# A change to a kernel

A Trainium2 kernel in raw Bass. Each change is traced through the code before it is run; then its result is given, and at the end why.

## The inputs

From the reference program:

~~~python
D_MODEL = 1024
BATCH = 1
SEQ = 256
DEPTH = 2
D_MIX = D_MODEL
CONV_CH = D_MIX // 4
CONV_WIDTH = 31
MLA_HEADS = 6
MLA_NOPE = 64
MLA_ROPE = 32
MLA_V = 64
MLA_Q_RANK = 256
MLA_KV_RANK = 128
DIFF_HEADS = 6
DIFF_HD = 32
DIFF_V = 2 * DIFF_HD
IN_COLS = 2 * CONV_CH + MLA_Q_RANK + MLA_KV_RANK + MLA_ROPE + 3 * DIFF_HEADS * DIFF_V
D_FF = 2816
N_EXPERTS = 8
TOP_K = 2
N_DENSE = (DEPTH + 1) // 2
N_MOE = DEPTH // 2
Q_BLOCK = 128
ROPE_THETA = 10000.0
RMS_EPS = 1e-6
LN_EPS = 1e-5
kernel_name = 'hybrid_conv_mla_diffattn_moe'
_drawn_inputs = setup_inputs
def setup_inputs(seed: int = 0) -> dict:
    key = jax.random.key(seed)
    ks = list(jax.random.split(key, 32))
    def nrm(shape, scale):
        return scale * jax.random.normal(ks.pop(), shape, jnp.float32)
    def gain(shape):
        return 1.0 + nrm(shape, 0.02)
    D, C, L = D_MODEL, CONV_CH, DEPTH
    return {
        'x': nrm((BATCH, SEQ, D), 1.0),
        'attn_norm': gain((L, D)),
        'w_in': nrm((L, D, IN_COLS), D ** -0.5),
        'b_glu': nrm((L, 2 * C), 0.02),
        'w_dw': nrm((L, CONV_WIDTH, C), CONV_WIDTH ** -0.5),
        'b_dw': nrm((L, C), 0.02),
        'conv_ln_g': gain((L, C)),
        'conv_ln_b': nrm((L, C), 0.02),
        'w_pw': nrm((L, C, C), C ** -0.5),
        'b_pw': nrm((L, C), 0.02),
        'q_norm': gain((L, MLA_Q_RANK)),
        'w_uq': nrm((L, MLA_Q_RANK, MLA_HEADS * (MLA_NOPE + MLA_ROPE)), MLA_Q_RANK ** -0.5),
        'kv_norm': gain((L, MLA_KV_RANK)),
        'w_ukv': nrm((L, MLA_KV_RANK, MLA_HEADS * (MLA_NOPE + MLA_V)), MLA_KV_RANK ** -0.5),
        'lambda_q1': nrm((L, DIFF_HD), 0.1),
        'lambda_k1': nrm((L, DIFF_HD), 0.1),
        'lambda_q2': nrm((L, DIFF_HD), 0.1),
        'lambda_k2': nrm((L, DIFF_HD), 0.1),
        'diff_subln': gain((L, DIFF_V)),
        'w_out': nrm((L, D_MIX, D), D_MIX ** -0.5),
        'ffn_norm': gain((L, D)),
        'w_gate_dense': nrm((N_DENSE, D, D_FF), D ** -0.5),
        'w_up_dense': nrm((N_DENSE, D, D_FF), D ** -0.5),
        'w_down_dense': nrm((N_DENSE, D_FF, D), D_FF ** -0.5),
        'w_router': nrm((N_MOE, D, N_EXPERTS), D ** -0.5),
        'w_gate_exp': nrm((N_MOE, N_EXPERTS, D, D_FF), D ** -0.5),
        'w_up_exp': nrm((N_MOE, N_EXPERTS, D, D_FF), D ** -0.5),
        'w_down_exp': nrm((N_MOE, N_EXPERTS, D_FF, D), D_FF ** -0.5),
        'final_norm': gain((D,)),
    }
def setup_inputs(seed=0):
    import zlib
    import numpy as np
    out = dict(_drawn_inputs(seed))
    spreads = {}
    factors = {'b_glu': 3.384,
     'conv_ln_g': 3.262,
     'conv_ln_b': 9.226,
     'q_norm': 8.0,
     'kv_norm': 7.732,
     'final_norm': 26.765,
     'b_pw': 6.217,
     'diff_subln': 4.838,
     'ffn_norm': 3.218}
    for name, (base, spread) in spreads.items():
        noise = np.random.default_rng([zlib.crc32(name.encode()), seed]).standard_normal(out[name].shape)
        drawn = base * np.exp(spread * noise) if base else spread * noise
        out[name] = __import__('jax').numpy.asarray(drawn.astype(out[name].dtype))
    for name, factor in factors.items():
        out[name] = (out[name] * factor).astype(out[name].dtype)
    return out
~~~

## The kernel

This version passes the check below. Parts that the changes do not touch are left out, as marked.

~~~python
import math
from contextlib import ExitStack
import numpy as np
import concourse.bass as bass
from concourse import mybir
ALU = mybir.AluOpType
ACT = mybir.ActivationFunctionType
AX = mybir.AxisListType
F32 = mybir.dt.float32
F32R = mybir.dt.float32r
I32 = mybir.dt.int32
U32 = mybir.dt.uint32
P = 128
D = 1024
T = 256
TT = T // P
KT = D // P
LAYERS = 2
CONV = 256
TAPS = 31
NOPE, ROPE, MV = 64, 32, 64
QR, KR = 256, 128
HEADS = 6
QD = NOPE + ROPE
KVD = NOPE + MV
HD, DV = 32, 64
FF = 2816
NE = 8
RMS_EPS, LN_EPS = 1e-6, 1e-5
# ... lines 30 to 36 left out
IN_PIECES = [(0, 256), (256, 256), (C_CQ, 256), (C_CKV, KR + ROPE), (C_DQ, 256), (C_DQ + 256, 256),
             (C_DQ + 512, 256), (C_DV, 192), (C_DV + 192, 192)]
NIN = len(IN_PIECES)
NOUT = 4
FC = 256
NCH = FF // FC
# ... lines 43 to 45 left out
NA = 2 * (NIN + NOUT) + NFF
# ... lines 47 to 50 left out
MID = 16
OD_STEPS = 7
MID_BANK = [0, 1, 2, 3, 0, 1, 2, 3, 0, 1, 2, 3, 0, 7, 7, 7]
MID_ACT = {0: 1, 1: 2, 2: 3, 3: 4, 5: 5, 6: 6, 7: 7, 8: 8, 9: 9}
ACT_MID_STEPS = 10
DVE_MID_STEPS = 15
MID_DVE = {4: 5, 10: 8, 11: 11, 12: 14}
UNITS = 3 * HEADS
# ... lines 59 to 68 left out
SETUP_V = 5 + 2 * LAYERS + HEADS
def ff_order():
    order = [("G", 0), ("U", 0)]
    for c in range(1, NCH):
# ... lines 73 to 78 stand in the diff
K_IOTA = K_U + P
K_R = K_IOTA + P
K_END1 = K_R + QD
# ... lines 82 to 108 left out
def build(nc, a, out):
    with ExitStack() as ctx:
# ... lines 111 to 113 left out
        def sem(name):
            return ctx.enter_context(nc.semaphore(name))
        bank = [ctx.enter_context(nc.psum_tensor(f"bank{i}", [P, 512], F32)) for i in range(8)]
# ... lines 117 to 121 left out
        hT_hi = sb("hT_hi", [P, KT, T], F32R)
        hT_lo = sb("hT_lo", [P, KT, T], F32R)
        consts = sb("consts", [P, K_END1])
# ... lines 125 to 127 left out
        ss = sb("ss", [P, TT])
        ms = sb("ms", [P, TT])
        rstd = sb("rstd", [P, TT])
        half_neg = sb("half_neg", [P, 2 * HEADS])
# ... lines 132 to 140 left out
        w_ukv = sb("w_ukv", [P, HEADS * KVD])
        tabs = sb("tabs", [P, K_END2])
        bias = sb("bias", [P, HEADS, 3 * P])
        vec_rows = sb("vec_rows", [V_END, P])
# ... lines 145 to 155 left out
        ckv = sb("ckv", [P, T])
        kr = sb("kr", [QD, T])
# ... lines 158 to 163 left out
        rot = sb("rot", [QD, 2, T])
        k_m = sb("k_m", [QD, HEADS, T])
        v_m = sb("v_m", [P, TT, HEADS * MV])
# ... lines 167 to 188 left out
        d_hi = sb("d_hi", [P, 2, 2, T], F32R)
        d_lo = sb("d_lo", [P, 2, 2, T], F32R)
# ... lines 191 to 232 left out
        y_lo = hT_lo[:, 4:8, :].rearrange("p a b -> p (a b)")
        ident = consts[:, K_ID:K_ID + P]
        upper = consts[:, K_U:K_U + P]
        iota = consts[:, K_IOTA:K_IOTA + P]
        rotate = consts[0:QD, K_R:K_R + QD]
        mask = tabs[:, K_MASK:K_MASK + 3 * P]
# ... lines 239 to 245 stand in the diff
        raw_in = [sem(f"raw_in{s}") for s in range(RAW_M)]
        gfin_in = sem("gfin_in")
        out_sent = sem("out_sent")
# ... lines 249 to 255 left out
        sumsq = sem("sumsq")
        ms_ready = sem("ms_ready")
        rstd_ready = sem("rstd_ready")
        xn_ready = sem("xn_ready")
        hT_mm = sem("hT_mm")
        hThi_done = sem("hThi_done")
        hTlo_done = sem("hTlo_done")
        proj_evac = sem("proj_evac")
        mid_mm = sem("mid_mm")
        mid_act = sem("mid_act")
        mid_dve = sem("mid_dve")
# ... lines 267 to 276 left out
        o_read = sem("o_read")
        od_step = sem("od_step")
        od_act = sem("od_act")
        od_pow = sem("od_pow")
# ... lines 281 to 286 stand in the diff
        act_t = sem("act_t")
        act_hi = sem("act_hi")
# ... lines 289 to 324 left out
        def out_done(l):
            return LAYER_PIECE0[l] + NIN + NOUT
        def dense_done(kind, c):
            return LAYER_PIECE0[0] + NIN + NOUT + ORDER.index((kind, c)) + 1
        def expert_done(i, kind, c):
            return NA + ORDER.index((kind, c)) + 1 + i * NFF
        def transposed_after(kind, c):
            if kind == "G" and c >= 1:
                return c - 1
            if kind == "D" and c == NCH - 2:
                return NCH - 1
            return None
        trunk_width = {}
        for l in range(LAYERS):
            for p in range(NIN):
# ... lines 340 to 346 stand in the diff
                t, s, _ = raw_slot(n)
                sp.dma_start(view(t), src).then_inc(s, 16)
            def load_small(l):
                sp.dma_start(w_pw[:], a["w_pw"][l].rearrange("(k p) n -> p k n", p=P)).then_inc(small_in, 16)
                sp.dma_start(w_uq[:], a["w_uq"][l].rearrange("(k p) n -> p k n", p=P)).then_inc(small_in, 16)
                sp.dma_start(w_ukv[:], a["w_ukv"][l]).then_inc(small_in, 16)
            for l in range(LAYERS):
                n0 = LAYER_PIECE0[l]
                for p, (c0, cn) in enumerate(IN_PIECES):
                    load(n0 + p, a["w_in"][l][:, c0:c0 + cn].rearrange("(k p) n -> p k n", p=P),
                         lambda t, p=p: in_piece_view(t, p))
# ... lines 358 to 364 stand in the diff
                    load_small(1)
                    for j, (kind, c) in enumerate(ORDER):
                        load(n0 + NIN + NOUT + j,
                             ff_src(a["w_gate_dense"][0], a["w_up_dense"][0], a["w_down_dense"][0], kind, c),
                             lambda t, kind=kind: ff_view(t, kind))
            def expert_loads(e, i, first):
                for j, (kind, c) in enumerate(ORDER):
                    if first and j < RAW_A:
                        sp.wait_ge(lo_ready, max(n for n in range(NA) if n % RAW_A == j) + 1)
                    elif first and j < RAW_M:
                        sp.wait_ge(x_upd, 12)
                    else:
                        sp.wait_ge(lo_ready, NA + j - RAW_M + 1 + i * NFF)
                    t, s, _ = expert_slot(i, j)
# ... lines 379 to 396 left out
        def _(pool):
# ... lines 398 to 408 left out
            nc.gpsimd.memset(half_neg[:], -0.5).then_inc(const_set, 1)
            nc.gpsimd.memset(eps_rms[:], RMS_EPS).then_inc(const_set, 1)
# ... lines 411 to 418 stand in the diff
                    pool.wait_ge(x_upd, 8)
                    nc.gpsimd.memset(u_pad[:], 0.0).then_inc(const_set, 1)
                pool.wait_ge(od_step, OD_STEPS * l + 5)
                nc.gpsimd.tensor_tensor(o_rstd[:].rearrange("p h t -> p (h t)"), o_ms[:].rearrange("p h t -> p (h t)"),
                                        half_neg[:], ALU.pow).then_inc(od_pow, 1)
                if l == LAYERS - 1:
                    pool.wait_ge(x_upd, 12)
                    pool.dma_start(g_bc[:], a["ffn_norm"][l:l + 1, :].broadcast_to([P, D])).then_inc(gfin_in, 16)
# ... lines 427 to 436 left out
        def _(act):
            A = nc.scalar.activation
            def split(n):
                w = trunk_width.get(n, PIECE)
                t, s, v = raw_slot(n)
                act.wait_ge(s, v)
                if n >= SPLIT:
                    act.wait_ge(piece_used, n - SPLIT + 1)
                A(hi_of(n)[:, 0:w], t[:, 0:w], ACT.Copy).then_inc(hi_ready, 1)
            def split_expert(i, j):
                t, s, v = expert_slot(i, j)
# ... lines 448 to 455 stand in the diff
                    if k % 2 == 0:
# ... lines 457 to 471 stand in the diff
            A(vecs[:], bank[4][:, 0:V_END], ACT.Copy).then_inc(setup_a, 1)
            act.wait_ge(setup_a, 1)
            for l in range(LAYERS):
# ... lines 475 to 482 stand in the diff
                split(n0 + 2)
                if l == 0:
                    act.wait_ge(setup_t, 2)
                    A(dw[:], bank[7][:, 0:2 * LAYERS * TAPS].rearrange("p (c w) -> p c w", c=2),
                      ACT.Copy).then_inc(setup_a, 1)
                    act.wait_ge(params_in, 16 * N_PARAMS)
                    A(wr_hi[:], wr[:], ACT.Copy).then_inc(setup_a, 1)
                def mid(g):
                    act.wait_ge(mid_mm, MID * l + g + 1)
                def mid_inc(ins):
                    ins.then_inc(mid_act, 1)
                for p in range(NIN):
# ... lines 495 to 525 left out
                    if p == 4:
                        mid(0)
                        A(rs[:, 0, :], bank[0][:, 0:T], ACT.Ln, scale=1.0 / QR, bias=eps_rms[:])
# ... lines 529 to 546 stand in the diff
                    if 1 <= k <= UNITS:
                        u = k - 1
                        act.wait_ge(s_max, 2 * (UNITS * l + u + 1))
                        if UNITS * l + u >= 2:
                            act.wait_ge(pt_mm, UNITS * l + u - 1)
# ... lines 552 to 555 left out
                    if 2 <= k < UNITS + 2:
                        u = k - 2
                        act.wait_ge(pt_mm, UNITS * l + u + 1)
# ... lines 559 to 573 stand in the diff
                              scale=neg_vecs[:, V_LNG + 2 * l + c:V_LNG + 2 * l + c + 1],
                              bias=neg_vecs[:, V_LNB + 2 * l + c:V_LNB + 2 * l + c + 1])
                            r = A(glu_a[:, c, :], cv[:, 0, c, :], ACT.Identity,
# ... lines 577 to 597 stand in the diff
                    norm_evac(1, V_FFN)
                    split(f0 + 1)
                    for j, (kind, c) in enumerate(ORDER):
                        if j + 2 < NFF:
                            split(f0 + j + 2)
                        if kind == "U":
                            act.wait_ge(piece_used, dense_done("U", c))
# ... lines 605 to 608 left out
                            for f in range(2):
                                act.wait_ge(prod_done, 2 * c + f + 1)
                                if c >= 2:
                                    act.wait_ge(piece_used, dense_done("D", c - 2))
# ... lines 613 to 655 left out
            act.wait_ge(x_upd, XU0 + n_items * 4)
            norm_squares(4)
            act.wait_ge(xn_ready, 5 * TT)
# ... lines 659 to 661 left out
        def _(dve):
            V = nc.vector
            def split(n):
                w = trunk_width.get(n, PIECE)
                dve.wait_ge(hi_ready, n + 1)
                V.tensor_tensor(lo_of(n)[:, 0:w], raw_slot(n)[0][:, 0:w], hi_of(n)[:, 0:w].bitcast(F32),
                                ALU.subtract).then_inc(lo_ready, 1)
            def split_expert(i, j):
                dve.wait_ge(hi_ready, NA + j + 1 + i * NFF)
# ... lines 671 to 681 stand in the diff
                    dve.wait_ge(hThi_done, KT * j + 2 * (k // 2) + 2)
# ... lines 683 to 692 stand in the diff
            norm_ms(0)
            norm_rows(0)
            split(0)
            dve.wait_ge(setup_a, 1)
            V.tensor_scalar(neg_vecs[:], vecs[:], -1.0, None, ALU.mult).then_inc(setup_v, 1)
            for l in range(LAYERS):
                n0 = LAYER_PIECE0[l]
# ... lines 700 to 728 left out
                ms_ = [DVE_MID_STEPS * l]
# ... lines 730 to 732 left out
                def mids(ins):
                    ms_[0] += 1
                    ins.then_inc(mid_dve, 1)
                def taps(lo, hi):
                    for w in range(lo, hi):
                        for c in range(2):
                            win = u_pad[:, c, w:w + T]
                            wc = dw[:, c, TAPS * l + w:TAPS * l + w + 1]
                            b = V_BDW + 2 * l + c
                            if w == 0:
                                conv(V.tensor_scalar(cv[:, 0, c, :], win, wc, vecs[:, b:b + 1], ALU.mult, ALU.add))
                            else:
                                dve.wait_ge(conv_step, cs[0] - 1)
                                conv(V.scalar_tensor_tensor(cv[:, w % 2, c, :], win, wc, cv[:, (w + 1) % 2, c, :],
                                                            ALU.mult, ALU.add))
# ... lines 748 to 757 left out
                def latents():
                    dve.wait_ge(mid_act, ACT_MID_STEPS * l + 1)
                    for c in range(2):
                        mids(V.scalar_tensor_tensor(cq[:, c, :], cq[:, c, :],
                                                    vecs[:, V_QN + 2 * l + c:V_QN + 2 * l + c + 1], rs[:, 0, :],
                                                    ALU.mult, ALU.mult))
                    mids(V.scalar_tensor_tensor(ckv[:], ckv[:], vecs[:, V_KVN + l:V_KVN + l + 1], rs[:, 1, :],
                                                ALU.mult, ALU.mult))
                for p in range(NIN):
                    dve_split = n0 + 3 + p
                    split(dve_split)
                    if l == 0 and p == 0:
                        setup()
                    if l == 0 and p == 4:
# ... lines 772 to 787 stand in the diff
                        wide = [QD, 2, T]
                        dve.wait_ge(mid_mm, MID * l + 11 + r3)
                        dve.wait_ge(mid_dve, ms_[0])
                        mids(V.tensor_tensor(pair, pair, cos.unsqueeze(1).broadcast_to(wide), ALU.mult))
                        mids(V.tensor_tensor(rot[:], bank[MID_BANK[10 + r3]][0:QD, :].rearrange("p (h t) -> p h t", h=2),
                                             sin.unsqueeze(1).broadcast_to(wide), ALU.mult))
                        dve.wait_ge(mid_dve, ms_[0])
# ... lines 795 to 804 left out
                def normalise(g):
                    u0, un = 4 * g, min(4, UNITS - 4 * g)
                    last = u0 + un - 1
# ... lines 808 to 827 left out
                for k in range(UNITS + 5):
                    if k < UNITS:
                        u = k
                        dve.wait_ge(s_mm, UNITS * l + u + 1)
                        if UNITS * l + u >= 2:
                            dve.wait_ge(exp_done, UNITS * l + u - 1)
# ... lines 834 to 839 left out
                        V.scalar_tensor_tensor(s_sb[:, u % 2, :], bank[u % 3][:, 0:3 * P], sc, bi,
                                               ALU.mult, ALU.add).then_inc(s_biased, 1)
                        dve.wait_ge(s_biased, UNITS * l + u + 1)
# ... lines 843 to 845 left out
                                        negate=True).then_inc(s_max, 1)
                    if k >= 8 and k % 4 == 0 and (k - 8) // 4 < 4:
# ... lines 848 to 879 stand in the diff
                        dve.wait_ge(od_step, ods[0])
# ... lines 881 to 892 stand in the diff
                    f0 = n0 + NIN + NOUT
                    split(f0)
                    norm_evac(1, V_FFN)
                    split(f0 + 1)
                    for j, (kind, c) in enumerate(ORDER):
                        if j + 2 < NFF:
                            split(f0 + j + 2)
                        if kind == "U":
                            for f in range(2):
# ... lines 902 to 904 left out
                                V.tensor_tensor(d_prod[:, c % 2, f, :], bank[(c % 2) * 2 + f][:, T:2 * T],
                                                d_sg[:, c % 2, f, :], ALU.mult).then_inc(prod_done, 1)
                            for f in range(2):
# ... lines 908 to 914 stand in the diff
            dve.wait_ge(hT_mm, 16)
            for t in range(TT):
                V.tensor_tensor(xn[:, t, :], xn[:, t, :], g_bc[:], ALU.mult).then_inc(h_rows, 1)
# ... lines 918 to 997 left out
            with dve.Fori(0, n_items) as i:
# ... lines 999 to 1029 left out
                for q in range(4):
                    t, n = q // 2, q % 2
                    dve.wait_ge(scat_mm, 4 * i + q + 1)
                    dve.wait_ge(x_upd, XU0 - 3 + q + 4 * i)
                    xs = x[:, t, n * 512:(n + 1) * 512]
# ... lines 1035 to 1043 stand in the diff
        def _(pe):
            M = nc.tensor.matmul
            def mm3(o, lh, ll, rh, rl, start, stop):
                M(o, lh, rh, start=start, stop=False)
# ... lines 1048 to 1062 stand in the diff
                n0 = LAYER_PIECE0[l]
                norm_transposes(2 * l)
                if l == 0:
                    nc.tensor.transpose(bank[4][:, 0:V_END], vec_rows[:], ident[0:V_END, 0:V_END]).then_inc(setup_t, 1)
                    pe.wait_ge(params_in, 16 * N_PARAMS)
                    nt = LAYERS * TAPS
# ... lines 1069 to 1072 left out
                def mid_start(g):
                    gp = g - 4
                    if gp in MID_ACT:
                        pe.wait_ge(mid_act, ACT_MID_STEPS * l + MID_ACT[gp])
                    else:
                        pe.wait_ge(mid_dve, DVE_MID_STEPS * l + MID_DVE[gp])
# ... lines 1079 to 1086 stand in the diff
                        pe.wait_ge(setup_a, 1 if p == 0 else 2)
                    b = bank[4 + p % 4]
                    wh, wl = in_piece_view(hi_of(n), p), in_piece_view(lo_of(n), p)
                    if p < 7:
# ... lines 1091 to 1096 stand in the diff
                        for t in range(TT):
                            for k in range(KT):
                                tok = slice(t * P, (t + 1) * P)
                                r = mm3(b[:, t * 192:(t + 1) * 192], hT_hi[:, k, tok], hT_lo[:, k, tok],
                                        wh[:, k, :], wl[:, k, :], k == 0, k == KT - 1)
                    r.then_inc(piece_used, 1)
                for p in range(NIN):
                    project(p)
                    if p == 4:
                        pe.wait_ge(proj_evac, NIN * l + 4)
# ... lines 1107 to 1113 stand in the diff
                            for hh in range(2):
                                h = 2 * r3 + hh
                                for c in range(2):
                                    r = M(bank[1 + r3][0:QD, hh * T:(hh + 1) * T], w_uq[:, c, h * QD:(h + 1) * QD],
                                          cq[:, c, :], start=c == 0, stop=c == 1)
# ... lines 1119 to 1136 stand in the diff
                      start=True, stop=True).then_inc(mid_mm, 1)
                def scores(u):
                    if u == 0:
                        pe.wait_ge(proj_evac, NIN * (l + 1))
                        pe.wait_ge(mid_dve, DVE_MID_STEPS * (l + 1))
                        pe.wait_ge(mid_act, ACT_MID_STEPS * (l + 1))
                    if u >= 3:
                        pe.wait_ge(s_biased, UNITS * l + u - 2)
                    if u < 2 * HEADS:
                        h, half = u // 2, u % 2
                        r0 = (h % 2) * DV + half * HD
                        q, kk = dqk[r0:r0 + HD, h // 2, :], dqk[r0:r0 + HD, 3 + h // 2, :]
                    else:
                        q, kk = q_m[:, u - 2 * HEADS, :], k_m[:, u - 2 * HEADS, :]
# ... lines 1151 to 1160 left out
                def values(u):
                    g = u // 4
                    pe.wait_ge(pt_ready, UNITS * l + u + 1)
                    if u % 4 == 0 and g >= 2:
                        pe.wait_ge(o_read, 5 * l + g - 1)
# ... lines 1166 to 1171 left out
                    M(o[:, DV:2 * DV], pt[:, 2 * P:3 * P], v[:, 1, h * DV:(h + 1) * DV], start=False, stop=True
                      ).then_inc(pv_mm, 1)
                for k in range(UNITS + 3):
                    if k < UNITS:
                        scores(k)
                    if 2 <= k < UNITS + 2:
# ... lines 1178 to 1239 stand in the diff
                                pe.wait_ge(prod_done, 2 * (c - 1))
# ... lines 1241 to 1246 stand in the diff
            pe.wait_ge(hTlo_done, 4 * KT)
            pe.wait_ge(setup_v, SETUP_V)
            for t in range(TT):
                tok = slice(t * P, (t + 1) * P)
                for k in range(KT):
# ... lines 1252 to 1282 left out
            with pe.Fori(0, n_items) as i:
                for j, (kind, c) in enumerate(ORDER):
                    pe.wait_ge(lo_ready, NA + j + 1 + i * NFF)
                    wh, wl = ff_view(hi_of(NA + j), kind), ff_view(lo_of(NA + j), kind)
# ... lines 1287 to 1339 left out
~~~

## The check

Each version is built for the chip and then run in the instruction-level simulator with its race detector on. The run must end, and the outputs must be finite and agree with the reference within bounds. A version can fail by a data race, a semaphore race, a deadlock, NaN or inf, wrong values, a read of memory that it has not written, or a refusal by the build. The simulator fills memory that was never written with NaN and refuses most reads of bytes that still belong to an earlier tile.

## Change 1, to the kernel above

~~~diff
--- before.py
+++ after.py
@@ -73,6 +73,7 @@
         order += [("G", c), ("U", c), ("D", c - 1)]
     return order + [("D", NCH - 1)]
 ORDER = ff_order()
+OUT_ORDER = [3, 0, 2, 1]
 V_ATTN, V_BGLU, V_BDW, V_LNG, V_LNB, V_BPW, V_QN, V_KVN, V_FFN, V_END = 0, 16, 24, 28, 32, 36, 40, 44, 46, 62
 K_ID = 0
 K_U = K_ID + P
@@ -239,7 +240,7 @@
         dist = tabs[:, K_DIST:K_DIST + 3 * P]
         cos = tabs[0:QD, K_COS:K_COS + T]
         sin = tabs[0:QD, K_SIN:K_SIN + T]
-        x_in = sem("x_in")
+        x_in = [sem(f"x_in{t}") for t in range(TT)]
         early_in = sem("early_in")
         params_in = sem("params_in")
         small_in = sem("small_in")
@@ -281,6 +282,7 @@
         yT_mm = sem("yT_mm")
         cat_hi = sem("cat_hi")
         cat_lo = sem("cat_lo")
+        acc_part = sem("acc_part")
         x_upd = sem("x_upd")
         sg_done = sem("sg_done")
         prod_done = sem("prod_done")
@@ -340,7 +342,14 @@
                 trunk_width[LAYER_PIECE0[l] + p] = KT * IN_PIECES[p][1]
         @block.sync
         def _(sp):
-            sp.dma_start(x[:], a["x"].rearrange("b (t p) d -> p (b t) d", p=P)).then_inc(x_in, 16)
+            for t in range(TT):
+                sp.dma_start(x[:, t, :], a["x"][0, t * P:(t + 1) * P, :]).then_inc(x_in[t], 16)
+            sp.dma_start(consts[:], a["table1"]).then_inc(early_in, 16)
+            rows = [("attn_norm", V_ATTN), ("b_glu", V_BGLU), ("b_dw", V_BDW), ("conv_ln_g", V_LNG),
+                    ("conv_ln_b", V_LNB), ("b_pw", V_BPW), ("q_norm", V_QN), ("kv_norm", V_KVN),
+                    ("ffn_norm", V_FFN)]
+            for (name, r0), r1 in zip(rows, [r for _, r in rows[1:]] + [V_END]):
+                sp.dma_start(vec_rows[r0:r1, :], a[name].rearrange("l (k p) -> (l k) p", p=P)).then_inc(early_in, 16)
             def load(n, src, view):
                 if n >= RAW_A:
                     sp.wait_ge(lo_ready, n - RAW_A + 1)
@@ -358,7 +367,8 @@
                     if l == 0 and p == 2:
                         load_small(0)
                 for i in range(NOUT):
-                    load(n0 + NIN + i, a["w_out"][l][i * 2 * P:(i + 1) * 2 * P, :].rearrange("(k p) n -> p k n", p=P),
+                    k0 = OUT_ORDER[i] * 2 * P
+                    load(n0 + NIN + i, a["w_out"][l][k0:k0 + 2 * P, :].rearrange("(k p) n -> p k n", p=P),
                          lambda t: ff_view(t, "D"))
                 if l == 0:
                     sp.wait_ge(mid_mm, MID)
@@ -411,8 +421,10 @@
             nc.gpsimd.memset(eps_ln[:], LN_EPS).then_inc(const_set, 1)
             nc.gpsimd.memset(u_pad[:], 0.0).then_inc(const_set, 1)
             def norm_pow(j):
-                pool.wait_ge(ms_ready, j + 1)
-                nc.gpsimd.tensor_tensor(rstd[:], ms[:], half_neg[:, 0:TT], ALU.pow).then_inc(rstd_ready, 1)
+                for t in range(TT):
+                    pool.wait_ge(ms_ready, TT * j + t + 1)
+                    nc.gpsimd.tensor_tensor(rstd[:, t:t + 1], ms[:, t:t + 1], half_neg[:, 0:1], ALU.pow
+                                            ).then_inc(rstd_ready, 1)
             for l in range(LAYERS):
                 norm_pow(2 * l)
                 if l > 0:
@@ -448,8 +460,12 @@
                 act.wait_ge(s, v)
                 act.wait_ge(piece_used, NA + j - SPLIT + 1 + i * NFF)
                 A(hi_of(NA + j), t, ACT.Copy).then_inc(hi_ready, 1)
-            def norm_squares(j):
+            def norm_squares(j, upd=None):
                 for t in range(TT):
+                    if upd is None:
+                        act.wait_ge(x_in[t], 16)
+                    else:
+                        act.wait_ge(x_upd, upd + 2 * t + 2)
                     A(xn[:, t, :], x[:, t, :], ACT.Square, accum_out=ss[:, t:t + 1]).then_inc(sumsq, 1)
             def norm_evac(j, g0):
                 for k in range(KT):
@@ -457,15 +473,8 @@
                         act.wait_ge(hT_mm, 4 * j + k // 2 + 1)
                     A(hT_hi[:, k, :], bank[k // 2][:, (k % 2) * T:(k % 2 + 1) * T], ACT.Copy,
                       scale=vecs[:, g0 + k:g0 + k + 1]).then_inc(hThi_done, 1)
-            act.dma_start(consts[:], a["table1"]).then_inc(early_in, 16)
-            rows = [("attn_norm", V_ATTN), ("b_glu", V_BGLU), ("b_dw", V_BDW), ("conv_ln_g", V_LNG),
-                    ("conv_ln_b", V_LNB), ("b_pw", V_BPW), ("q_norm", V_QN), ("kv_norm", V_KVN),
-                    ("ffn_norm", V_FFN)]
-            for (name, r0), r1 in zip(rows, [r for _, r in rows[1:]] + [V_END]):
-                act.dma_start(vec_rows[r0:r1, :], a[name].rearrange("l (k p) -> (l k) p", p=P)).then_inc(early_in, 16)
             nc.scalar.preload_act_table_set("natural_log_exp_and_others")
             act.wait_ge(const_set, 5)
-            act.wait_ge(x_in, 16)
             norm_squares(0)
             split(0)
             act.wait_ge(setup_t, 1)
@@ -475,8 +484,7 @@
                 n0 = LAYER_PIECE0[l]
                 if l > 0:
                     nc.scalar.preload_act_table_set("natural_log_exp_and_others")
-                    act.wait_ge(x_upd, 8)
-                    norm_squares(2 * l)
+                    norm_squares(2 * l, 4)
                     split(n0)
                 split(n0 + 1)
                 norm_evac(2 * l, V_ATTN + KT * l)
@@ -529,18 +537,20 @@
                         A(rs[:, 1, :], bank[0][:, T:2 * T], ACT.Ln, scale=1.0 / KR, bias=eps_rms[:]).then_inc(conv_act, 1)
                         act.wait_ge(conv_act, CA * l + 1)
                         mid_inc(A(rs[:], rs[:], ACT.Exp, scale=-0.5))
-                    if p == 6:
+                    if p == 5:
                         for r3 in range(3):
                             mid(1 + r3)
                             mid_inc(A(q_m[:, 2 * r3:2 * r3 + 2, :],
                                       bank[1 + r3][0:QD, :].rearrange("p (h t) -> p h t", h=2), ACT.Copy))
-                for t in range(TT):
-                    mid(5 + t)
-                    mid_inc(A(v_m[:, t, :], bank[1 + t][:, 0:HEADS * MV], ACT.Copy))
-                for r3 in range(3):
-                    mid(7 + r3)
-                    mid_inc(A(k_m[0:NOPE, 2 * r3:2 * r3 + 2, :],
-                              bank[MID_BANK[7 + r3]][0:NOPE, :].rearrange("p (h t) -> p h t", h=2), ACT.Copy))
+                    if p == 6:
+                        for t in range(TT):
+                            mid(5 + t)
+                            mid_inc(A(v_m[:, t, :], bank[1 + t][:, 0:HEADS * MV], ACT.Copy))
+                    if p == 7:
+                        for r3 in range(3):
+                            mid(7 + r3)
+                            mid_inc(A(k_m[0:NOPE, 2 * r3:2 * r3 + 2, :],
+                                      bank[MID_BANK[7 + r3]][0:NOPE, :].rearrange("p (h t) -> p h t", h=2), ACT.Copy))
                 act.wait_ge(mid_dve, DVE_MID_STEPS * l + 6)
                 mid_inc(A(k_m[NOPE:QD, :, :], kr[NOPE:QD, :].unsqueeze(1).broadcast_to([ROPE, HEADS, T]), ACT.Copy))
                 for k in range(UNITS + 4):
@@ -559,15 +569,15 @@
                         if UNITS * l + u >= 2:
                             act.wait_ge(pv_mm, UNITS * l + u - 1)
                         A(pt_sb[:, u % 2, :], bank[3 + u % 2][:, 0:3 * P], ACT.Copy).then_inc(pt_ready, 1)
-                    if k == 6:
+                    if k == 13:
                         act.wait_ge(conv_step, CS * l + CS_CENTRED)
                         A(glu_e[:], cv[:, 1], ACT.Square).then_inc(conv_act, 1)
-                    if k == 8:
+                    if k == 15:
                         mid(14)
                         A(ln_rs[:], bank[7][:, 0:T], ACT.Ln, scale=1.0 / CONV, bias=eps_ln[:]).then_inc(conv_act, 1)
                         act.wait_ge(conv_act, CA * l + 3)
                         A(ln_rs[:], ln_rs[:], ACT.Exp, scale=-0.5).then_inc(conv_act, 1)
-                    if k == 10:
+                    if k == 16:
                         act.wait_ge(conv_step, CS * l + CS_NORMED)
                         for c in range(2):
                             A(glu_e[:, c, :], cv[:, 0, c, :], ACT.Exp,
@@ -577,21 +587,21 @@
                                   scale=vecs[:, V_LNG + 2 * l + c:V_LNG + 2 * l + c + 1],
                                   bias=vecs[:, V_LNB + 2 * l + c:V_LNB + 2 * l + c + 1])
                         r.then_inc(conv_act, 1)
-                    if k == 14:
+                    if k == UNITS + 1:
                         mid(15)
                         for c in range(2):
                             A(hT_hi[:, c, :], bank[7][:, c * T:(c + 1) * T], ACT.Identity,
                               bias=vecs[:, V_BPW + 2 * l + c:V_BPW + 2 * l + c + 1]).then_inc(cat_hi, 1)
-                    if k == 18:
+                    if k == 17:
                         act.wait_ge(od_step, OD_STEPS * l + 3)
                         A(od_sq[:], od[:], ACT.Square).then_inc(od_act, 1)
-                for r3 in range(3):
-                    act.wait_ge(yT_mm, 3 * l + r3 + 1)
+                for m, r3 in enumerate((2, 1, 0)):
+                    act.wait_ge(yT_mm, 3 * l + m + 1)
                     A(hT_hi[:, 2 + 2 * r3:4 + 2 * r3, :], bank[r3][:].rearrange("p (c t) -> p c t", c=2),
                       ACT.Copy).then_inc(cat_hi, 1)
-                split(n0 + 12)
-                act.wait_ge(x_upd, 8 * l + 4)
-                norm_squares(2 * l + 1)
+                    if m == 0:
+                        split(n0 + 12)
+                norm_squares(2 * l + 1, 8 * l)
                 if l == 0:
                     f0 = n0 + NIN + NOUT
                     split(f0)
@@ -671,11 +681,13 @@
                 V.tensor_tensor(lo_of(NA + j), expert_slot(i, j)[0], hi_of(NA + j).bitcast(F32),
                                 ALU.subtract).then_inc(lo_ready, 1)
             def norm_ms(j):
-                dve.wait_ge(sumsq, TT * (j + 1))
-                V.tensor_scalar(ms[:], ss[:], 1.0 / D, RMS_EPS, ALU.mult, ALU.add).then_inc(ms_ready, 1)
+                for t in range(TT):
+                    dve.wait_ge(sumsq, TT * j + t + 1)
+                    V.tensor_scalar(ms[:, t:t + 1], ss[:, t:t + 1], 1.0 / D, RMS_EPS, ALU.mult, ALU.add
+                                    ).then_inc(ms_ready, 1)
             def norm_rows(j):
-                dve.wait_ge(rstd_ready, j + 1)
                 for t in range(TT):
+                    dve.wait_ge(rstd_ready, TT * j + t + 1)
                     V.tensor_scalar(xn[:, t, :], x[:, t, :], rstd[:, t:t + 1], None, ALU.mult).then_inc(xn_ready, 1)
             def norm_evac(j, g0):
                 for k in range(KT):
@@ -683,10 +695,12 @@
                     V.scalar_tensor_tensor(hT_lo[:, k, :], bank[k // 2][:, (k % 2) * T:(k % 2 + 1) * T],
                                            vecs[:, g0 + k:g0 + k + 1], hT_hi[:, k, :].bitcast(F32),
                                            ALU.mult, ALU.subtract).then_inc(hTlo_done, 1)
-            def add_to_x(done, banks):
+            def add_to_x(done, a, banks):
                 for q in range(4):
                     t, n = q // 2, q % 2
-                    if q == 0:
+                    if q < 3:
+                        dve.wait_ge(acc_part, 3 * a + q + 1)
+                    else:
                         dve.wait_ge(piece_used, done)
                     V.tensor_tensor(x[:, t, n * 512:(n + 1) * 512], x[:, t, n * 512:(n + 1) * 512], banks[q][:],
                                     ALU.add).then_inc(x_upd, 1)
@@ -772,16 +786,16 @@
                         setup_lambda()
                     if p == 1:
                         glu()
-                    if p >= 2 and p != 5:
-                        t0 = {2: 0, 3: 5, 4: 9, 6: 13, 7: 18, 8: 24}[p]
-                        taps(t0, {2: 5, 3: 9, 4: 13, 6: 18, 7: 24, 8: TAPS}[p])
+                    if p == 4:
+                        latents()
                     if p == 5:
-                        latents()
-                dve.wait_ge(mid_mm, MID * l + 5)
-                mids(V.tensor_tensor(kr[:], kr[:], cos, ALU.mult))
-                mids(V.tensor_tensor(rot[:, 0, :], bank[0][0:QD, 0:T], sin, ALU.mult))
-                dve.wait_ge(mid_dve, ms_[0])
-                mids(V.tensor_tensor(kr[:], kr[:], rot[:, 0, :], ALU.add))
+                        dve.wait_ge(mid_mm, MID * l + 5)
+                        mids(V.tensor_tensor(kr[:], kr[:], cos, ALU.mult))
+                        mids(V.tensor_tensor(rot[:, 0, :], bank[0][0:QD, 0:T], sin, ALU.mult))
+                        dve.wait_ge(mid_dve, ms_[0])
+                        mids(V.tensor_tensor(kr[:], kr[:], rot[:, 0, :], ALU.add))
+                    if p >= 6:
+                        taps(3 * (p - 6), 3 * (p - 5))
                 def rope_q():
                     for r3 in range(3):
                         pair = q_m[:, 2 * r3:2 * r3 + 2, :]
@@ -848,32 +862,34 @@
                         normalise((k - 8) // 4)
                     if k == UNITS + 3:
                         normalise(4)
-                    if k == 5:
+                    if k <= 10:
+                        taps(9 + 2 * k, 11 + 2 * k)
+                    if k == 12:
                         dve.wait_ge(mid_mm, MID * l + 14)
                         mean = bank[7][:, 0:T].unsqueeze(1).broadcast_to([P, 2, T])
                         conv(V.scalar_tensor_tensor(cv[:, 1], mean, -1.0 / CONV, cv[:, 0], ALU.mult, ALU.add))
-                    if k == 9:
+                    if k == 15:
                         dve.wait_ge(conv_act, CA * l + 4)
                         conv(V.tensor_tensor(cv[:, 0], cv[:, 1], ln_rs[:].unsqueeze(1).broadcast_to([P, 2, T]), ALU.mult))
-                    if k == 11:
+                    if k == 17:
                         dve.wait_ge(conv_act, CA * l + 5)
                         conv(V.tensor_scalar(glu_e[:], glu_e[:], 1.0, None, ALU.add))
                         dve.wait_ge(conv_step, cs[0])
                         conv(V.reciprocal(glu_e[:], glu_e[:]))
                         dve.wait_ge(conv_step, cs[0])
                         conv(V.tensor_tensor(glu_a[:], glu_a[:], glu_e[:], ALU.mult))
-                    if k == 15:
+                    if k == UNITS + 2:
                         for c in range(2):
                             dve.wait_ge(cat_hi, 5 * l + 2)
                             V.scalar_tensor_tensor(hT_lo[:, c, :], bank[7][:, c * T:(c + 1) * T],
                                                    vecs[:, V_BPW + 2 * l + c:V_BPW + 2 * l + c + 1],
                                                    hT_hi[:, c, :].bitcast(F32), ALU.add, ALU.subtract).then_inc(cat_lo, 1)
-                    if k == 19:
+                    if k == 18:
                         dve.wait_ge(od_act, l + 1)
                         odst(V.tensor_reduce(o_ss[:], od_sq[:], AX.X, ALU.add))
                         dve.wait_ge(od_step, ods[0])
                         odst(V.tensor_scalar(o_ms[:], o_ss[:], 1.0 / DV, LN_EPS, ALU.mult, ALU.add))
-                    if k == 20:
+                    if k == 19:
                         dve.wait_ge(od_pow, l + 1)
                         odst(V.tensor_tensor(od_sq[:], od[:], o_rstd[:].unsqueeze(3).broadcast_to([P, HEADS, 2, DV]),
                                              ALU.mult))
@@ -881,12 +897,13 @@
                         dst = xn[:, :, HEADS * MV:2 * HEADS * MV].rearrange("p t (h d) -> p h t d", h=HEADS)
                         gain = subln[:, l].unsqueeze(1).unsqueeze(1).broadcast_to([P, HEADS, 2, DV])
                         odst(V.tensor_tensor(dst, od_sq[:], gain, ALU.mult))
-                for r3 in range(3):
-                    dve.wait_ge(cat_hi, 5 * l + 3 + r3)
+                for m, r3 in enumerate((2, 1, 0)):
+                    if m == 1:
+                        split(n0 + 12)
+                    dve.wait_ge(cat_hi, 5 * l + 3 + m)
                     V.tensor_tensor(hT_lo[:, 2 + 2 * r3:4 + 2 * r3, :], bank[r3][:].rearrange("p (c t) -> p c t", c=2),
                                     hT_hi[:, 2 + 2 * r3:4 + 2 * r3, :].bitcast(F32), ALU.subtract).then_inc(cat_lo, 1)
-                split(n0 + 12)
-                add_to_x(out_done(l), bank[3:7])
+                add_to_x(out_done(l), 2 * l, bank[3:7])
                 norm_ms(2 * l + 1)
                 norm_rows(2 * l + 1)
                 if l == 0:
@@ -908,7 +925,7 @@
                                 dve.wait_ge(act_hi, 2 * c + f + 1)
                                 V.tensor_tensor(d_lo[:, c % 2, f, :], d_prod[:, c % 2, f, :],
                                                 d_hi[:, c % 2, f, :].bitcast(F32), ALU.subtract).then_inc(act_lo, 1)
-                    add_to_x(dense_done("D", NCH - 1), bank[4:8])
+                    add_to_x(dense_done("D", NCH - 1), 1, bank[4:8])
                 else:
                     norm_evac(3, V_FFN + KT)
             dve.wait_ge(gfin_in, 16)
@@ -1035,9 +1052,9 @@
                     V.scalar_tensor_tensor(xs, bank[6 + q % 2][:], g_col[:, t:t + 1], xs, ALU.mult, ALU.add
                                            ).then_inc(x_upd, 1)
             norm_ms(4)
-            dve.wait_ge(rstd_ready, 5)
             dve.wait_ge(gfin_in, 32)
             for t in range(TT):
+                dve.wait_ge(rstd_ready, 4 * TT + t + 1)
                 V.scalar_tensor_tensor(xn[:, t, :], x[:, t, :], rstd[:, t:t + 1], g_bc[:], ALU.mult, ALU.mult
                                        ).then_inc(xn_ready, 1)
         @block.tensor
@@ -1048,15 +1065,15 @@
                 M(o, lh, rl, start=False, stop=False)
                 return M(o, ll, rh, start=False, stop=stop)
             def norm_transposes(j):
-                for b in range(4):
-                    if b == 0:
-                        pe.wait_ge(xn_ready, TT * (j + 1))
-                    for kk in range(2):
-                        for t in range(TT):
+                for t in range(TT):
+                    pe.wait_ge(xn_ready, TT * j + t + 1)
+                    for b in range(4):
+                        for kk in range(2):
                             k = 2 * b + kk
                             r = nc.tensor.transpose(bank[b][:, kk * T + t * P:kk * T + (t + 1) * P],
                                                     xn[:, t, k * P:(k + 1) * P], ident)
-                    r.then_inc(hT_mm, 1)
+                        if t == TT - 1:
+                            r.then_inc(hT_mm, 1)
             pe.wait_ge(early_in, 16 * N_EARLY)
             pe.wait_ge(const_set, 5)
             for l in range(LAYERS):
@@ -1079,8 +1096,6 @@
                 def project(p):
                     n = n0 + p
                     pe.wait_ge(lo_ready, n + 1)
-                    if p == 0:
-                        pe.wait_ge(hTlo_done, KT * (2 * l + 1))
                     if p >= 4:
                         pe.wait_ge(proj_evac, NIN * l + p - 3)
                     elif l == 0 and p in (0, 3):
@@ -1091,6 +1106,8 @@
                         cols = [(0, P), (P, P)] if p != 3 else [(0, P), (KR - NOPE, QD)]
                         for m, (c0, cn) in enumerate(cols):
                             for k in range(KT):
+                                if p == 0 and m == 0:
+                                    pe.wait_ge(hTlo_done, KT * 2 * l + k + 1)
                                 r = mm3(b[0:cn, m * T:(m + 1) * T], wh[:, k, c0:c0 + cn], wl[:, k, c0:c0 + cn],
                                         hT_hi[:, k, :], hT_lo[:, k, :], k == 0, k == KT - 1)
                     else:
@@ -1107,7 +1124,7 @@
                         for c in range(2):
                             M(bank[0][:, 0:T], ones[:], sq_q[:, c, :], start=c == 0, stop=c == 1)
                         M(bank[0][:, T:2 * T], ones[:], sq_kv[:], start=True, stop=True).then_inc(mid_mm, 1)
-                    if p == 6:
+                    if p == 5:
                         pe.wait_ge(small_in, 48 * (l + 1))
                         pe.wait_ge(mid_dve, DVE_MID_STEPS * l + 3)
                         for r3 in range(3):
@@ -1119,18 +1136,20 @@
                             r.then_inc(mid_mm, 1)
                         mid_start(4)
                         M(bank[0][0:QD, 0:T], rotate, kr[:], start=True, stop=True).then_inc(mid_mm, 1)
-                for t in range(TT):
-                    mid_start(5 + t)
-                    wv = w_ukv[:].rearrange("p (h n) -> p h n", h=HEADS)[:, :, NOPE:]
-                    M(bank[1 + t][:, 0:HEADS * MV], ckv[:, t * P:(t + 1) * P], wv, start=True, stop=True
-                      ).then_inc(mid_mm, 1)
-                for r3 in range(3):
-                    mid_start(7 + r3)
-                    for hh in range(2):
-                        h = 2 * r3 + hh
-                        r = M(bank[MID_BANK[7 + r3]][0:NOPE, hh * T:(hh + 1) * T], w_ukv[:, h * KVD:h * KVD + NOPE], ckv[:],
-                              start=True, stop=True)
-                    r.then_inc(mid_mm, 1)
+                    if p == 6:
+                        for t in range(TT):
+                            mid_start(5 + t)
+                            wv = w_ukv[:].rearrange("p (h n) -> p h n", h=HEADS)[:, :, NOPE:]
+                            M(bank[1 + t][:, 0:HEADS * MV], ckv[:, t * P:(t + 1) * P], wv, start=True, stop=True
+                              ).then_inc(mid_mm, 1)
+                    if p == 7:
+                        for r3 in range(3):
+                            mid_start(7 + r3)
+                            for hh in range(2):
+                                h = 2 * r3 + hh
+                                r = M(bank[MID_BANK[7 + r3]][0:NOPE, hh * T:(hh + 1) * T],
+                                      w_ukv[:, h * KVD:h * KVD + NOPE], ckv[:], start=True, stop=True)
+                            r.then_inc(mid_mm, 1)
                 for r3 in range(3):
                     mid_start(10 + r3)
                     M(bank[MID_BANK[10 + r3]][0:QD, :], rotate, q_m[:, 2 * r3:2 * r3 + 2, :].rearrange("p h t -> p (h t)"),
@@ -1178,62 +1197,72 @@
                         transposes(k - 2)
                     if k >= 3:
                         values(k - 3)
-                    if k == 4:
+                    if k == 11:
                         pe.wait_ge(conv_step, CS * l + CS_TAPS)
                         for c in range(2):
                             r = M(bank[7][:, 0:T], ones[:], cv[:, 0, c, :], start=c == 0, stop=c == 1)
                         r.then_inc(mid_mm, 1)
-                    if k == 7:
+                    if k == 14:
                         pe.wait_ge(conv_act, CA * l + 2)
                         for c in range(2):
                             r = M(bank[7][:, 0:T], ones[:], glu_e[:, c, :], start=c == 0, stop=c == 1)
                         r.then_inc(mid_mm, 1)
-                    if k == 13:
+                    if k == 18:
                         pe.wait_ge(conv_step, CS * (l + 1))
                         for m in range(2):
                             for c in range(2):
                                 r = M(bank[7][:, m * T:(m + 1) * T], w_pw[:, c, m * P:(m + 1) * P], glu_a[:, c, :],
                                       start=c == 0, stop=c == 1)
                         r.then_inc(mid_mm, 1)
-                pe.wait_ge(o_read, 5 * (l + 1))
-                pe.wait_ge(od_step, OD_STEPS * (l + 1))
-                for r3 in range(3):
+                def y_transposes(r3):
                     for kk in range(2):
                         for t in range(TT):
                             c0 = (2 * r3 + kk) * P
                             r = nc.tensor.transpose(bank[r3][:, kk * T + t * P:kk * T + (t + 1) * P],
                                                     xn[:, t, c0:c0 + P], ident)
                     r.then_inc(yT_mm, 1)
+                pe.wait_ge(od_step, OD_STEPS * (l + 1))
+                y_transposes(2)
                 for i in range(NOUT):
+                    if i == 1:
+                        pe.wait_ge(o_read, 5 * (l + 1))
+                        y_transposes(1)
+                        y_transposes(0)
                     n = n0 + NIN + i
                     pe.wait_ge(lo_ready, n + 1)
-                    pe.wait_ge(cat_lo, 5 * l + 2 + i)
+                    pe.wait_ge(cat_lo, 5 * l + (3, 3, 4, 5)[i])
                     wh, wl = ff_view(hi_of(n), "D"), ff_view(lo_of(n), "D")
-                    for kk in range(2):
-                        k = 2 * i + kk
-                        for q in range(4):
-                            t, nn = q // 2, q % 2
-                            r = mm3(bank[3 + q][:], hT_hi[:, k, t * P:(t + 1) * P], hT_lo[:, k, t * P:(t + 1) * P],
-                                    wh[:, kk, nn * 512:(nn + 1) * 512], wl[:, kk, nn * 512:(nn + 1) * 512],
-                                    k == 0, k == KT - 1)
+                    last = i == NOUT - 1
+                    order = [(kk, q) for q in range(4) for kk in range(2)] if last else \
+                            [(kk, q) for kk in range(2) for q in range(4)]
+                    for kk, q in order:
+                        k, t, nn = 2 * OUT_ORDER[i] + kk, q // 2, q % 2
+                        r = mm3(bank[3 + q][:], hT_hi[:, k, t * P:(t + 1) * P], hT_lo[:, k, t * P:(t + 1) * P],
+                                wh[:, kk, nn * 512:(nn + 1) * 512], wl[:, kk, nn * 512:(nn + 1) * 512],
+                                i == 0 and kk == 0, last and kk == 1)
+                        if last and kk == 1 and q < 3:
+                            r.then_inc(acc_part, 1)
                     r.then_inc(piece_used, 1)
                 norm_transposes(2 * l + 1)
                 if l == 0:
                     f0 = n0 + NIN + NOUT
-                    pe.wait_ge(hTlo_done, 2 * KT)
                     for j, (kind, c) in enumerate(ORDER):
                         n = f0 + j
                         pe.wait_ge(lo_ready, n + 1)
                         wh, wl = ff_view(hi_of(n), kind), ff_view(lo_of(n), kind)
                         if kind == "D":
                             pe.wait_ge(act_lo, 2 * c + 2)
-                            for f in range(2):
-                                for q in range(4):
-                                    t, nn = q // 2, q % 2
-                                    tok = slice(t * P, (t + 1) * P)
-                                    r = mm3(bank[4 + q][:], d_hi[:, c % 2, f, tok], d_lo[:, c % 2, f, tok],
-                                            wh[:, f, nn * 512:(nn + 1) * 512], wl[:, f, nn * 512:(nn + 1) * 512],
-                                            c == 0 and f == 0, c == NCH - 1 and f == 1)
+                            last = c == NCH - 1
+                            order = [(f, q) for q in range(4) for f in range(2)] if last else \
+                                    [(f, q) for f in range(2) for q in range(4)]
+                            for f, q in order:
+                                t, nn = q // 2, q % 2
+                                tok = slice(t * P, (t + 1) * P)
+                                r = mm3(bank[4 + q][:], d_hi[:, c % 2, f, tok], d_lo[:, c % 2, f, tok],
+                                        wh[:, f, nn * 512:(nn + 1) * 512], wl[:, f, nn * 512:(nn + 1) * 512],
+                                        c == 0 and f == 0, last and f == 1)
+                                if last and f == 1 and q < 3:
+                                    r.then_inc(acc_part, 1)
                             r.then_inc(piece_used, 1)
                         else:
                             if kind == "G" and c >= 2:
@@ -1241,6 +1270,8 @@
                             for f in range(2):
                                 o = bank[(c % 2) * 2 + f][:, 0:T] if kind == "G" else bank[(c % 2) * 2 + f][:, T:2 * T]
                                 for k in range(KT):
+                                    if j == 0 and f == 0:
+                                        pe.wait_ge(hTlo_done, KT + max(k + 1, 2))
                                     r = mm3(o, wh[:, k, f * P:(f + 1) * P], wl[:, k, f * P:(f + 1) * P],
                                             hT_hi[:, k, :], hT_lo[:, k, :], k == 0, k == KT - 1)
                             r.then_inc(piece_used, 1)
~~~

### Trace

1. Hunks in order.
 - `OUT_ORDER = [3, 0, 2, 1]`; `x_in` becomes two semaphores; new `acc_part`.
 - SP: `x` loaded per `t`; `consts`/`vec_rows` loads move from ACT to SP; `w_out` pieces permuted.
 - Pool, ACT, DVE: `norm_pow`, `norm_squares`, `norm_ms`, `norm_rows` work per `t` (`ss`, `ms`, `rstd`, `xn`).
 - ACT: q, v and k copies move to p = 5, 6, 7; convolution steps to k = 13, 15, 16, 19; od square to 17; y evacuation in order 2, 1, 0 around `split(n0 + 12)`.
 - DVE: `add_to_x` per bank; latents at p = 4, key rope at p = 5, taps over p >= 6 and k <= 10; later steps moved.
 - PE: transposes `t`-outer; per-k `hTlo_done` waits; mid groups inside the projection loop; steps at k = 11, 14, 18; y transposes split; last output and D pieces q-outer.

2. Loads. Each `x_in[t]` has one DMA, and ACT waits 16 on it. `early_in` still gets one consts load and nine row loads, and PE waits `16 * N_EARLY`; `N_EARLY` is left out, but the moved list is unchanged. The full total is awaited. `norm_squares(4)` takes `upd=None`, so its `x_in` waits are already met; the printed `x_upd` wait before it does the ordering. Closed.

3. Norm counts. j=0 uses `ms_ready` 1, 2 and `rstd_ready` 1, 2; j=4 uses 9, 10, and the final code waits `4 * TT + t + 1`. The x waits: `norm_squares(1, 0)` 2, 4; `norm_squares(2, 4)` 6, 8; `norm_squares(3, 8)` 10, 12. x has grown by 4 per `add_to_x`, so each names exactly the two halves of row t. DVE rereads x in `norm_rows` only after x_upd, sumsq, ms_ready and rstd_ready have chained. The Pool operands are [P, 1] in SBUF. Closed.

4. Does square t=0 overwrite `xn` while PE still transposes it? `x_upd` 2 needs `acc_part` 1 and 2, incremented by matmuls behind all y transposes, and matmuls finish in program order. Closed.

5. `norm_transposes`: hT_mm rises only at t=1, once per bank, so four per call. Bank 3 was an output accumulator; its DVE read is in `add_to_x`, which precedes `norm_rows` on DVE, and PE waits for `xn_ready`. Banks 0..2 were read for y before that. Closed.

6. Finer waits. Layer 1, p=0: `KT*2+k+1` runs 17..24, the range of j=2. Bank 4 is not a norm bank. Dense j=0: `KT + max(k+1, 2)` starts at 10: G(0), f=0 overwrites bank 0, whose last readers are DVE k=0, 1. Bank 1 is written at f=1, after 16. Closed.

7. Mid groups. ACT increments: rs 1, q 2..4, v 5, 6, k 7..9, final copy 10, as `MID_ACT` assumes. DVE: latents 1..3, key 4..6, rope 7 on; `MID_DVE[4]=5` is the read of bank 0. Cycle? PE p=4 posts group 0, ACT p=4 gives mid_act 1, DVE p=4 gives latents 3, PE p=5 runs groups 1..4, DVE p=5 waits mid_mm 5. PE project(5) needs lo_ready n0+6, given at DVE p=3. At PE p=6 group 5 needs mid_act 2 from ACT p=5. At p=7 groups 7, 8, 9 need mid_act 4, mid_dve 5, mid_act 5, all earlier. No cycle. PE reads `kr` in group 4 before DVE overwrites it, because DVE waits mid_mm 5.

8. Taps: p = 6, 7, 8 give 0..9; k=0 gives 9, 10; k=10 gives 29, 30. All 31, in order; tap 30 lands in `cv[:, 0]`, which PE reads at k=11.

9. Attention chain for deadlock. PE k=11 waits taps (DVE k=10, which needs PE k=10). DVE k=12 waits group 13 from PE k=11. ACT k=13 waits centred. PE k=14 waits conv_act 2. ACT k=15 waits group 14; its `pt_sb` copy of unit 13 needs PE k=15, whose values(12) needs o_read 2 from DVE k=12. DVE k=15 waits conv_act 4 from ACT k=15. ACT k=16 waits normed; DVE k=17 waits conv_act 5; PE k=18 waits the last conv step; ACT k=19 waits group 15; DVE k=20 waits cat_hi 2. Each points backward. `glu_e` is rewritten at ACT k=16 only after PE's k=14 read, through group 14. Bank 7 is rewritten at PE k=14 after centring, and at k=18 after the Ln read, through conv_act. Closed.

10. od: normalise(2) runs at DVE k=16, so od_step 3 must come by then: the passing code had it before DVE k=19, with normalise(3) only at 20. ACT 17, DVE 18, Pool pow, DVE 19 follow in line.

11. Early `y_transposes(2)`, with no `o_read` wait. It reads columns 512..767 of `xn`; the od write covers 384..767, and od_step 7 ends it. It writes bank 2, last holding scores of u=17, which DVE read at k=17 and then waited `s_biased` for. Closed.

12. Riskiest: piece i=0 writes banks 3..6 before `o_read`. Where values land is left out; banks 5 and 6 are the likely ones. Its wait is cat_lo 5l+3, whose third increment is DVE m=0 after the loop, behind normalise(4) at k=21; DVE is strict FIFO. Banks 3 and 4 were copied by ACT before pt_ready 18, which values(17) waited for. So ordered.

13. cat_lo for i = 0..3: `(3, 3, 4, 5)`. Pieces are k = 6-7, 0-1, 4-5, 2-3; y chunks come as r3 = 2, 1, 0, that is k = 6-7, 4-5, 2-3. Matches. The SP row slice uses the same `OUT_ORDER[i]`.

14. Does `split(n0 + 12)` after m=0 block? It waits `piece_used` n0+13-SPLIT. SPLIT is left out, but ACT's split of n0+11 already ran before any output piece, so SPLIT is at least 3 and at most i=0 is awaited. Piece i=0 needs only m=0 results, lo_ready n0+10 and no m=1 work. PE then makes y_transposes(1). No cycle.

15. Accumulators: start at i=0, kk=0 (D: c=0, f=0), stop at last kk per bank. In the last piece q=0..2 post acc_part, q=3 posts piece_used; a = 0, 1, 2 gives 1..3, 4..6, 7..9. DVE reads bank 3 while PE is in bank 4, so no shared bank. Closed.

16. Aliases among left-out buffers cannot be tested. Printed lines show no fault; the riskiest access is piece i=0 on banks 3..6, closed by the third cat_lo increment behind normalise(4). The forecast is a pass.

Verdict before the run: it passes the check (chance of passing: 84 in 100).

### Result

The version passed the check.

## Why change 1 passed

A near version failed with a data race:

~~~text
PsumBankConflict: PSUM bank conflict (core 0): PE WRITE(bank0) and the earlier DVE READ(bank0) both use PSUM bank 0, partitions 0-31, and nothing orders them: the earlier instruction is DVE instruction #216 and engine PE is only synchronized with DVE instructions through #215.
[cut]
~~~

From that version to this one:

~~~diff
--- before.py
+++ after.py
@@ -1272,5 +1272,5 @@
                                 for k in range(KT):
                                     if j == 0 and f == 0:
-                                        pe.wait_ge(hTlo_done, KT + k + 1)
+                                        pe.wait_ge(hTlo_done, KT + max(k + 1, 2))
                                     r = mm3(o, wh[:, k, f * P:(f + 1) * P], wl[:, k, f * P:(f + 1) * P],
                                             hT_hi[:, k, :], hT_lo[:, k, :], k == 0, k == KT - 1)
~~~

The place that could most easily have broken is the first dense G matmul, c = 0, f = 0. `norm_transposes(2 * l + 1)` with l = 0 fills banks 0 to 3 with two k tiles each, and DVE's `norm_evac` reads `bank[k // 2]`, so both k = 0 and k = 1 are reads of bank 0. The matmul then writes `bank[(c % 2) * 2 + f][:, 0:T]`, which is bank 0 again.

Change 1 removes `pe.wait_ge(hTlo_done, 2 * KT)`, which covered all eight reads, and puts a wait before each k. What keeps it right is `max(k + 1, 2)`: the first matmul waits for KT + 2 = 10, so both bank 0 reads have ended.

The near version waits for `KT + k + 1`, 9 at k = 0. That orders PE behind the first bank 0 read only. The message fits: nothing orders PE's write of bank 0 behind DVE #216's read of it, and PE is synchronized with DVE only through #215, likely the reads for k = 1 and k = 0. The two touch different columns when k = 1, but the rule, in the Trainium skill's PSUM page and in the message, goes by bank and partitions.

Bank 1 is first written at f = 1, after the k = 7 wait for 16.

On a chip. No chip run of this version is shown, and a pass in the simulator leaves that open.

The trace in hindsight. The forecast was right. Step 6 decided it: "starts at 10: G(0), f=0 overwrites bank 0, whose last readers are DVE k=0, 1", which is exactly the pair the near version leaves unordered. Step 12 ranked another access as riskiest, and the pass bears that order out in the simulator.

Step 7 is false in "given at DVE p=3": `dve_split = n0 + 3 + p` splits piece n0 + 5 at p = 2, which brings `lo_ready` to n0 + 6. The slip is harmless, since p = 2 is earlier still. Step 8's "0..9" is right only as a half-open range, taps 0 to 8.

Step 14 holds, though SPLIT is not printed. DVE splits n0 + 11 at p = 8, before the rope steps that PE's `scores(0)` waits for, so ACT's split of n0 + 11 ran before any output piece. Its wait for n0 + 12 - SPLIT therefore cannot exceed n0 + 9, and SPLIT is at least 3.

Steps 2, 10, 12 and 16 also lean on left-out lines; the pass settles these doubts for the simulator only.

To carry over. When one wait for a whole evacuation is split into a wait per tile, check that the first write into a PSUM bank still waits for every tile read from that bank, not only the tile that supplies its operand.
